# A change to a kernel

A Trainium2 kernel in raw Bass. Each change is traced through the code before it is run; then its result is given, and at the end why.

## The inputs

From the reference program:

~~~python
D_MODEL = 1024
BATCH = 1
SEQ = 256
DEPTH = 1
GRID_W = 64
D_MIX = D_MODEL
D_CONV = D_MIX // 2
D_ATTN = D_MIX - D_CONV
HEAD_DIM = 64
N_HEADS = D_ATTN // HEAD_DIM
CONV_WIDTH = 31
NA_ROWS = 8
NA_COLS = 16
D_FF = -(-8 * D_MODEL // (3 * 256)) * 256
D_IN = 2 * D_CONV + 3 * D_ATTN
EPS = 1e-6
DEPTH_2 = 2
CHUNK = 64
ATTN_WIDTH = D_MODEL // 2
ATTN_HEADS = ATTN_WIDTH // HEAD_DIM
ROPE_DIM = HEAD_DIM // 4
ROPE_THETA = 500000.0
IDX_HEADS = 4
IDX_DIM = 64
IDX_SCALE = (IDX_DIM ** -0.5) * (IDX_HEADS ** -0.5)
TOPK_MAX = 256
QBLOCK = 64
CONV_WIDTH_2 = D_MODEL // 2
CONV_GROUPS = 8
CONV_K = 3
N_BRANCH = 2
MLP_HIDDEN = 4 * D_MODEL
PROJ_SIZES = (ATTN_WIDTH, ATTN_WIDTH, ATTN_WIDTH, IDX_HEADS * IDX_DIM, IDX_DIM, IDX_HEADS,
              CONV_WIDTH_2, CONV_WIDTH_2, CONV_WIDTH_2, N_BRANCH * D_MODEL)
IN_COLS = sum(PROJ_SIZES)
_drawn_inputs = setup_inputs
def setup_inputs(seed=0):
    out = dict(first_inputs(seed))
    for name, value in second_inputs(seed + 1).items():
        if name != "x":
            out[name + "_2"] = value
    return out
def setup_inputs(seed=0):
    import zlib
    import numpy as np
    out = dict(_drawn_inputs(seed))
    spreads = {}
    factors = {'q_norm_g': 5.871,
     'k_norm_g': 7.095,
     'conv_ln_g': 2.86,
     'conv_ln_b': 3.057,
     'norm_final_2': 23.686,
     'rpb': 7.03,
     'norm2_g': 4.217,
     'norm_mix_2': 3.178,
     'norm_mlp_2': 9.408}
    for name, (base, spread) in spreads.items():
        noise = np.random.default_rng([zlib.crc32(name.encode()), seed]).standard_normal(out[name].shape)
        drawn = base * np.exp(spread * noise) if base else spread * noise
        out[name] = __import__('jax').numpy.asarray(drawn.astype(out[name].dtype))
    for name, factor in factors.items():
        out[name] = (out[name] * factor).astype(out[name].dtype)
    return out
~~~

## The kernel

This version passes the check below. Parts that the changes do not touch are left out, as marked.

~~~python
from contextlib import ExitStack, contextmanager
import numpy as np
import concourse.bass as bass
from concourse import mybir
F32 = mybir.dt.float32
F32R = mybir.dt.float32r
ALU = mybir.AluOpType
ACT = mybir.ActivationFunctionType
AX_X = mybir.AxisListType.X
P = 128
D = 1024
T = 256
NT = T // P
KD = D // P
HEADS, DH = 8, 64
DA = HEADS * DH
KA = DA // P
GRID_W, NA_ROWS, NA_COLS = 64, 8, 16
GRID_ROWS = T // GRID_W
TAPS = 31
RPB_COLS = 2 * NA_COLS - 1
HALF_W = GRID_W // NT
# ... lines 23 to 32 stand in the diff
LAYERS = 2
IDX_HEADS = 4
CHUNK, TOPK = 64, 64
CONV_K = 3
ROPE_HALF = 8
EPS = 1e-6
SCALE = DH ** -0.5
IDX_SCALE = (64 ** -0.5) * (IDX_HEADS ** -0.5)
OUTSIDE = -1e30
NOT_ADMISSIBLE = -1e38
TAKEN = -3e38
COLS = 256
UNIT = 2048
# ... lines 46 to 54 left out
L_TOKEN_COLS = [IQ0, 0, DA, 2 * DA]
L_COLS = [CC0, CC0 + 256, CH0, CH0 + 256, CB0, CB0 + 256] + [G0 + COLS * i for i in range(8)]
A_COLS = [512, 0, 768, 256]
A_TOKEN_COLS = [1024, 1536, 2048]
# ... lines 59 to 62 left out
L_FIRST = 8
# ... lines 64 to 67 left out
SHIFTS = 4
SHIFT_CH = P // SHIFTS
TAP_SETS = (TAPS + SHIFTS - 1) // SHIFTS
SHIFTED = SHIFTS * (TAP_SETS - 1) + T
GROUPS = KA * SHIFTS
HALF_GROUPS = GROUPS // 2
DVE_SETS = 4
DVE_TAPS = 2 * DVE_SETS * SHIFTS
# ... lines 76 to 87 left out
class Chain:
    def __init__(self, eng, sem):
        self.eng, self.sem, self.n, self.run = eng, sem, 0, 0
    def link(self, ins):
        self.n += 1
        ins.then_inc(self.sem, 1)
        self.eng.wait_ge(self.sem, self.n + self.run)
    def link_apart(self, ins, scratch):
        self.link(ins)
        self.eng.memset(scratch, 0.0)
    @contextmanager
    def loop(self, turns, per):
        with self.eng.Fori(0, turns) as i:
            n, run = self.n, self.run
            self.run = run + per * i
            yield i
            assert self.n - n == per, (self.n - n, per)
            self.n, self.run = n + per * turns, run
def build(nc, d):
    w_in = d["w_in"][0].rearrange("(k p) n -> p k n", p=P)
    w_out = d["w_out"][0].rearrange("(k p) n -> p k n", p=P)
    w_gate = d["w_gate"][0].rearrange("(k p) n -> p k n", p=P)
    w_up = d["w_up"][0].rearrange("(k p) n -> p k n", p=P)
# ... lines 111 to 122 stand in the diff
        def sb(name, shape, dt=F32):
            return ctx.enter_context(nc.sbuf_tensor(name, shape, dt))
        def sem(name):
            return ctx.enter_context(nc.semaphore(name))
        raw = sb("raw", [P, RING, UNIT])
        whi = sb("whi", [P, SPLIT, UNIT], F32R)
        wlo = sb("wlo", [P, SPLIT, UNIT], F32R)
        x = sb("x", [P, NT, D])
        xn = sb("xn", [P, 4, 512])
        uhl = sb("uhl", [P, KD, 2 * T], F32R)
        mhi = sb("mhi", [P, KD, T], F32R)
        mlo = sb("mlo", [P, KD, T], F32R)
        big = sb("big", [P, 16, T])
        qtok = sb("qtok", [P, NT, DA])
        ktok = sb("ktok", [P, NT, DA])
# ... lines 138 to 142 left out
        cu = sb("cu", [P, KA, T + 2 * PAD + 1])
        y = sb("y", [P, KA, T])
        cB = sb("cB", [P, KA, T])
        ident = sb("ident", [P, P])
# ... lines 147 to 154 left out
        ss = sb("ss", [P, 16])
        sd = sb("sd", [P, 16])
        rn = sb("rn", [P, 16])
        mx = sb("mx", [P, 4, NT])
        nmx = sb("nmx", [P, 4, NT])
        den = sb("den", [P, 4, NT])
        rden = sb("rden", [P, 4, NT])
        rni = sb("rni", [P, NT])
        rnb = sb("rnb", [P, T])
        m8 = sb("m8", [P, 8])
        apart = sb("apart", [P, 1])
# ... lines 166 to 172 stand in the diff
        xnt = xn[:].rearrange("p (t a) b -> p t (a b)", t=NT)
        expo = [xn[:, b, :].rearrange("p (t k) -> p t k", t=NT) for b in range(4)]
        grid_expo = [xn[:, b, :].rearrange("p (t r c) -> p t r c", t=NT, r=GRID_ROWS) for b in range(4)]
        iqtok = y[:, 0:2, :]
        iktok = y[:, 2, :].rearrange("p (t c) -> p t c", t=NT)
        iqT = prob[:, 0, :].rearrange("p (c t) -> p c t", c=2)
        ikT = prob[:, 1, 0:T]
        cC = qtok[:].rearrange("p a (b t) -> p (a b) t", t=T)
        cH = ktok[:].rearrange("p a (b t) -> p (a b) t", t=T)
        lnsq, lne = cC, cH
        lnsd, lnr = xn[:, 0, 0:T], xn[:, 1, 0:T]
        gfin = qT[:].rearrange("p a b -> p (a b)")
# ... lines 185 to 193 stand in the diff
        rq = itmp[:, 2, 0:16]
        kcol = itmp[:, 1, 0:DVE_SETS * SHIFTS * KA]
# ... lines 196 to 202 stand in the diff
        S_BANK, O_BANK = (acc[0], acc[1]), acc[3]
        MU, VAR, CONV_BANK = col[1], col[2], (acc[2], acc[3], col[2], col[0])
        landed = [sem(f"landed{i}") for i in range(RING)]
        w_hi = sem("w_hi")
        w_lo = sem("w_lo")
        used = sem("used")
        x_in = [sem(f"x_in{h}") for h in range(2)]
        a_low = sem("a_low")
        a_sum = sem("a_sum")
        half_in = sem("half_in")
        half_hi = sem("half_hi")
# ... lines 214 to 228 stand in the diff
        sq_done = sem("sq_done")
        sd_done = sem("sd_done")
        u_ps = sem("u_ps")
        u_hi = sem("u_hi")
        u_lo = sem("u_lo")
        evac = sem("evac")
        fevac = sem("fevac")
        flow = sem("flow")
        rn_ok = sem("rn_ok")
        diag_ok = sem("diag_ok")
        rb_ps = sem("rb_ps")
# ... lines 240 to 246 left out
        qk_ps = sem("qk_ps")
# ... lines 248 to 263 left out
        shift_in = sem("shift_in")
# ... lines 265 to 316 left out
        def rotate(eng, link, v, nh, tmp):
# ... lines 318 to 325 left out
            link(eng.tensor_tensor(x1s, x1, sin, ALU.mult))
# ... lines 327 to 329 left out
            return 4 * k + i - 3
        def turned(k, i, c):
            return 8 * k + 2 * i + c // 2 + 1
        def quarter_bank(i, c, layer):
            pair = ((acc[0], col[2]), (acc[2], col[3]), (acc[1], col[0] if layer else acc[0]),
                    (acc[3], col[1] if layer else acc[2]))[i]
            return pair[c // 2][:, c % 2 * P:c % 2 * P + P]
        def first_bank(f):
            return (acc + [col[2], col[3]] + acc)[f][:, 0:T]
        def chunk_count(k, i, c):
            return 16 * k + 4 * i + c + 1
# ... lines 341 to 349 stand in the diff
            return buf[:, 2 * s:2 * s + 2, :]
        def first_block(a):
            return isinstance(a, int) and a == 0
        def feature_dst(j):
            return (cC, cH, cB)[(j - 8) // 2][:, 2 * (j % 2):2 * (j % 2) + 2, :] if j < 14 else \
                big[:, 2 * (j - 14):2 * (j - 14) + 2, :]
        def turned_probs(a, h, kt, t0, t1):
            if first_block(a):
                at, bank = kt * T, (acc[2], col[3])[h % 2]
            elif h % 2 == 0:
                at, bank = kt * T, acc[2]
            else:
                at, bank = (T, acc[3]) if kt == 0 else (T - P, acc[2])
            return bank[:, at + t0 * P:at + t1 * P]
        def logits(h):
            return big[:, 2 * h:2 * h + 2, :].rearrange("p a b -> p (a b)")
        def keys(a, t):
            return T if first_block(a) else P * (t + 1)
        block = ctx.enter_context(nc.Block())
        @block.sync
        def _(sp):
            def load(u, src, size=UNIT, free=...):
                free = u if free is ... else free
                if free is not None and not (isinstance(u.turns, int) and u.st < RING):
                    sp.wait_ge(w_lo, free.upto(RING))
                dst = raw[:, u.slot, 0:size].rearrange("p (k n) -> p k n", n=src.shape[-1])
                sp.dma_start(dst, src).then_inc(landed[u.slot], 16)
            for h in range(2):
                cs = slice(h * 512, h * 512 + 512)
                sp.dma_start(x[:, :, cs], d["x"][0].rearrange("(t p) n -> p t n", p=P)[:, :, cs]).then_inc(x_in[h], 16)
            first = w_in[:, :, A_COLS[0]:A_COLS[0] + COLS]
            into = raw[:, 0, :].rearrange("p (k n) -> p k n", n=COLS)
            sp.dma_start(into[:, 0:KD // 2, :], first[:, 0:KD // 2, :]).then_inc(half_in, 16)
# ... lines 383 to 396 stand in the diff
            def taps_of(w, n):
                return bass.AP(tensor=d["params"].tensor, offset=(G_N + w * KA) * P,
                               ap=[[SHIFTS * KA * P, n], [SHIFT_CH, GROUPS], [1, SHIFT_CH]])
            for j in range(1, A_OUT):
                if j < len(A_COLS):
                    load(a_unit(j), w_in[:, :, A_COLS[j]:A_COLS[j] + COLS])
                else:
                    h, at = j % 2, A_TOKEN_COLS[j // 2 - 2]
                    load(a_unit(j), w_in[:, 4 * h:4 * h + 4, at:at + DA])
                if j == 1:
                    for s in range(SHIFTS):
                        n = (TAPS - s + SHIFTS - 1) // SHIFTS
                        sp.dma_start(krow[0:GROUPS * n, SHIFT_CH * s:SHIFT_CH * s + SHIFT_CH], taps_of(s, n)).then_inc(taps_in, 16)
                    sp.dma_start(crow, d["params"][G_N:G_N + DVE_SETS * SHIFTS * KA, :]).then_inc(taps_in, 16)
                    sp.dma_start(krow[GROUPS * (TAP_SETS - 1):GROUPS * TAP_SETS, SHIFT_CH * (SHIFTS - 1):P], taps_of(TAPS - 1, 1))\
# ... lines 412 to 428 stand in the diff
                if i == 0:
                    shift_store(1)
                if i == 1:
                    shift(1)
            load(a_unit(A_FF), w_gate[:, :, 0:COLS])
            load(a_unit(A_FF + 1), w_up[:, :, 0:COLS])
            with sp.Fori(0, LOOPS) as i:
                for q in range(2):
                    at = i * (2 * COLS) + (1 + q) * COLS
                    load(a_unit(A_FF + 2 + 3 * q, i), w_gate[:, :, bass.ds(at, COLS)])
                    load(a_unit(A_FF + 3 + 3 * q, i), w_up[:, :, bass.ds(at, COLS)])
                    load(a_unit(A_FF + 4 + 3 * q, i), w_down[:, bass.ds(i * 4 + 2 * q, 2), :])
            load(a_unit(A_UNITS - 1), w_down[:, 2 * FF_BLOCKS - 2:2 * FF_BLOCKS, :])
            with sp.Fori(0, LAYERS) as l:
                def of(w):
                    return w[:, bass.ds(l, 1)].rearrange("p l k n -> p (l k) n")
                for j in range(L_CONV):
                    h, at = j % 2, (L_TOKEN_COLS[j // 2] if j < L_FIRST else L_COLS[j - L_FIRST])
                    if j < L_FIRST:
                        n = IDXW if j < 2 else DA
                        load(l_unit(l, j), of(w_in2)[:, 4 * h:4 * h + 4, at:at + n], KD // 2 * n,
                             None if j == 2 else l_unit(l, 2 if j == 1 else j))
                    else:
                        load(l_unit(l, j), of(w_in2)[:, :, at:at + COLS])
                for at, w in ((L_CONV, w_conv2), (L_ATTN, w_attn2)):
                    for i in range(4):
                        load(l_unit(l, at + i), of(w)[:, :, COLS * i:COLS * i + COLS], KA * COLS)
                for i in range(4):
                    load(l_unit(l, L_MIX + i), of(w_mix2)[:, 2 * i:2 * i + 2, :])
                load(l_unit(l, L_MLP), of(w_mup2)[:, :, 0:COLS])
                with sp.Fori(0, LOOPS) as i:
                    for q in range(3):
                        load(l_unit(l, L_MLP + 1 + 2 * q, i), of(w_mup2)[:, :, bass.ds(i * (3 * COLS) + (1 + q) * COLS, COLS)])
                        load(l_unit(l, L_MLP + 2 + 2 * q, i), of(w_mdown2)[:, bass.ds(i * 6 + 2 * q, 2), :])
                load(l_unit(l, L_UNITS - 1), of(w_mdown2)[:, 2 * MLP_BLOCKS - 2:2 * MLP_BLOCKS, :])
            sp.wait_ge(w_lo, A_UNITS + LAYERS * L_UNITS - 2)
            sp.dma_start(gfin, d["norm_final_2"].partition_broadcast(P)).then_inc(gfin_in, 16)
            for t, h, ready in ((0, 1, fin), (0, 0, fin_act), (1, 1, fin)):
                sp.wait_ge(ready, t + 1)
                cs = slice(h * 512, h * 512 + 512)
                sp.dma_start(d["out"][0, t * P:(t + 1) * P, cs], xnt[:, t, cs]).then_inc(out_done, 16)
            sp.wait_ge(out_done, 2 * 16 * NT)
        @block.tensor
        def _(pe):
# ... lines 473 to 476 left out
            def token_half(u, h, banks, n=DA, k=None, between=None):
                wh, wl = (w[:, u.buf, 0:KD // 2 * n].rearrange("p (k n) -> p k n", n=n) for w in (whi, wlo))
                pe.wait_ge(w_hi, u.upto())
# ... lines 480 to 512 left out
            def wide_features(u, n, between=None):
                pe.wait_ge(w_hi, u.upto())
# ... lines 515 to 520 left out
            def wide_features_after(k, u, n):
                pe.wait_ge(w_hi, u.upto())
# ... lines 523 to 531 left out
            def first_features(u):
                for h in range(2):
                    pe.wait_ge((half_hi, w_hi)[h], 1)
# ... lines 535 to 558 left out
            def turn_quarter(k, i, layer=False):
                t, h = QUARTERS[i]
                pe.wait_ge(x_new, quarter_count(k, i))
                for c in range(4):
# ... lines 563 to 565 left out
                    tr = pe.transpose(quarter_bank(i, c, layer), x[:, t, f * P:f * P + P], ident[:])
                    if c % 2:
                        tr.then_inc(u_ps, 1)
            def last_rows(parts, k=None, ready=None, layer=False):
                for i, (t, h) in enumerate(FINAL if k is None else QUARTERS):
                    tok, cs = slice(t * P, t * P + P), slice(h * 512, h * 512 + 512)
                    for n, (u, hi_in, lo_in) in enumerate(parts):
# ... lines 573 to 600 left out
            def parameter_transposes():
                pe.wait_ge(par_in, 16)
                pe.transpose(col[0][:, 0:G_N], grow[0:G_N, :], ident[0:G_N, 0:G_N]).then_inc(par_ps, 1)
            def tap_transposes():
                pe.wait_ge(taps_in, 16 * (SHIFTS + 2))
                pe.transpose(acc[2][:, 0:TAP_SETS * GROUPS], krow[:], ident[:])
                n = DVE_SETS * SHIFTS * KA
                pe.transpose(acc[2][:, P:P + n], crow, ident[0:n, 0:n]).then_inc(kx_ps, 1)
            def turn(tok, n, by_halves=False):
                for b in range(2):
                    bank = acc[2 * n + b]
                    for c in range(2):
                        for t in range(NT):
                            f = 2 * b + c
                            out = bank[:, c * T + t * P:c * T + t * P + P]
                            if by_halves:
                                out = bank[:, c * T:c * T + T].rearrange("d (h r c) -> d r h c", h=NT, r=GRID_ROWS)[:, 2 * t:2 * t + 2, :, :]
                            tr = pe.transpose(out, tok[:, t, f * P:f * P + P], ident[:])
                    tr.then_inc(qk_ps, 1)
            def score_pair(a, p):
                pe.wait_ge(qk_T, 4 * a + 4)
                if p >= 1:
                    pe.wait_ge(s_max, HEADS * a + 2 * p)
                for t in range(NT):
                    n = keys(a, t)
                    for e in range(2):
                        off = DH * e
                        mm = pe.matmul(S_BANK[e][:, t * T:t * T + n], qT[off:off + DH, p, t * P:t * P + P],
                                       kT[off:off + DH, p, 0:n], start=True, stop=True)
                        if t == NT - 1:
# ... lines 631 to 649 stand in the diff
                pe.wait_ge(p_ok, HEADS * a + h + 1)
                if h >= 2:
                    pe.wait_ge(p_T, HEADS * a + h - 1)
                for kt in range(NT):
                    for t in range(NT):
                        if kt * P >= keys(a, t):
                            continue
                        tr = pe.transpose(turned_probs(a, h, kt, t, t + 1), expo[h % 4][:, t, kt * P:kt * P + P], ident[:])
                tr.then_inc(p_ps, 1)
            def value_pair(a, p):
                pe.wait_ge(p_T, HEADS * a + 2 * p + 2)
                if p >= 1:
                    pe.wait_ge(o_lo, HEADS // 2 * a + p)
                for kt in range(NT):
                    t0 = 0 if kt * P < keys(a, 0) else P
                    for e in range(2):
                        off, h = DH * e, 2 * p + e
                        probs = prob[:, e, kt * T + t0:kt * T + T]
                        if first_block(a):
                            probs = probs.rearrange("k (t r c) -> k r t c", t=NT, r=GRID_ROWS)
# ... lines 670 to 673 left out
            pe.wait_ge(consts, 4)
            keep_warm(WARM_START)
            parameter_transposes()
            for f in range(KD):
# ... lines 678 to 681 left out
                for t in range(NT):
                    tr = pe.transpose(first_bank(f)[:, t * P:t * P + P], x[:, t, f * P:f * P + P], ident[:])
                tr.then_inc(u_ps, 1)
            def convolve(c):
                first = DVE_SETS if c < 2 else 0
                for g in range(first, TAP_SETS):
                    for q in range(SHIFTS):
                        mm = pe.matmul(CONV_BANK[c][SHIFT_CH * q:SHIFT_CH * q + SHIFT_CH, 0:T], kst[2 * (c % 2) + q // 2][:, g, q % 2, :],
                                       shifted[:, SHIFTS * (c % 2) + q, SHIFTS * g:SHIFTS * g + T], start=g == first, stop=g == TAP_SETS - 1)
                mm.then_inc(conv_ps, 1)
            for j in range(A_OUT):
# ... lines 693 to 714 left out
                if j == 7:
                    pe.wait_ge(kst_ok, 1)
                    pe.wait_ge(shift_in, 16 * 2 * SHIFTS)
                    convolve(0)
                    convolve(1)
                if j == 7 or j == 8:
# ... lines 721 to 724 left out
                    turn((qtok, ktok)[n], n, n == 0)
# ... lines 726 to 732 left out
            for p in range(HEADS // 2 - 1):
# ... lines 734 to 738 left out
                if p == 0:
                    pe.wait_ge(kst_ok, 2)
                    pe.wait_ge(shift_in, 2 * 16 * 2 * SHIFTS)
# ... lines 742 to 762 left out
            def conv_rows(i):
                pe.wait_ge(w_hi, a_unit(A_OUT + 2 + i).upto())
# ... lines 765 to 789 left out
            for l in range(LAYERS):
                k = 2 + 2 * l
                for j in range(L_CONV):
# ... lines 793 to 806 left out
                    if j == 3:
                        pe.wait_ge(idx_tok, 2 * l + 2)
                        for c in range(2):
                            for t in range(NT):
                                pe.transpose(acc[0][:, c * T + t * P:c * T + t * P + P],
                                             iqtok[:, t, c * P:c * P + P], ident[:])
                        for t in range(NT):
                            tr = pe.transpose(acc[1][:, t * P:t * P + P], iktok[:, t, :], ident[:])
# ... lines 815 to 826 left out
                    if j == 6:
                        pe.wait_ge(lgt_sb, IDX_HEADS * l + IDX_HEADS)
                        pe.wait_ge(rope_tok, 2 * l + 1)
                        turn(qtok, 0)
                    if j == 7:
                        pe.wait_ge(rope_tok, 2 * l + 2)
                        turn(ktok, 1)
# ... lines 834 to 886 left out
        def _(act):
            chain = Chain(act, act_chain)
            def split(u, size=UNIT):
# ... lines 890 to 892 left out
                act.activation(whi[:, u.buf, 0:size], raw[:, u.slot, 0:size], ACT.Copy).then_inc(w_hi, 1)
            def raw_hi(k, gain, at, middle=None, layer=False):
                for i, (t, h) in enumerate(QUARTERS):
                    if i == 2 and middle:
                        middle()
                    for c in range(4):
# ... lines 899 to 901 left out
                        act.activation(uhi[:, f, t * P:t * P + P], quarter_bank(i, c, layer), ACT.Copy,
                                       scale=gain[:, at + f:at + f + 1]).then_inc(u_hi, 1)
            def squares(k):
# ... lines 905 to 909 left out
                for t in range(NT):
                    junk = xnt[:, t, :] if isinstance(k, int) and k == 0 else big[:, 4 * t:4 * t + 4, :].rearrange("p a b -> p (a b)")
# ... lines 912 to 918 left out
            def exps(a, h):
                act.wait_ge(s_max, HEADS * a + h + 1)
                for t in range(NT):
                    p = grid_probs(h, t) if first_block(a) else expo[h % 4][:, t, 0:keys(a, t)]
                    act.activation(p, p, ACT.Exp, bias=nmx[:, h % 4, t:t + 1], accum_out=den[:, h % 4, t:t + 1]).then_inc(s_exp, 1)
            def copy_probs(a, h):
                act.wait_ge(p_ps, HEADS * a + (h if first_block(a) else h // 2 * 2 + 1) + 1)
                if h >= 2:
                    act.wait_ge(o_ps, HEADS * a + h - 1)
                if first_block(a):
# ... lines 929 to 940 left out
            def copy_turned(a, n, dst, gain=1.0):
                for b in range(2):
                    act.wait_ge(qk_ps, 4 * a + 2 * n + b + 1)
# ... lines 944 to 951 left out
            def split_half(h):
                cs = slice(h * UNIT // 2, h * UNIT // 2 + UNIT // 2)
                act.wait_ge((half_in, landed[0])[h], 16)
                act.activation(whi[:, 0, cs], raw[:, 0, cs], ACT.Copy).then_inc((half_hi, w_hi)[h], 1)
# ... lines 956 to 961 left out
            act.wait_ge(consts, 4)
# ... lines 963 to 974 left out
            for j in range(A_OUT):
                u = a_unit(j)
                n = (j - 6) // 2
                if j == 6 or j == 8:
                    act.wait_ge(evac, j // 2 - 2)
                    act.activation(xn[:, 0:2, :], (qtok, ktok)[n][:], ACT.Square).then_inc(qsq, 1)
# ... lines 981 to 995 left out
                if j == 0:
                    act.wait_ge(kx_ps, 1)
                    act.activation(kx[:], acc[2][:, 0:TAP_SETS * GROUPS], ACT.Copy).then_inc(kx_sb, 1)
                    act.activation(kcol, acc[2][:, P:P + DVE_SETS * SHIFTS * KA], ACT.Copy).then_inc(kx_sb, 1)
# ... lines 1000 to 1004 left out
                elif j in (5, 7, 9):
# ... lines 1006 to 1009 left out
                    evacuate_tokens(u, j // 2, (qtok, ktok, vtok)[j // 2 - 2])
# ... lines 1011 to 1084 left out
            for l in range(LAYERS):
# ... lines 1086 to 1093 left out
                for j in range(L_CONV):
# ... lines 1095 to 1122 left out
                    elif j in (3, 5, 7):
                        evacuate_tokens(u, j // 2 + 1, (qtok, ktok, vtok)[j // 2 - 1])
                    elif j >= L_FIRST:
                        act.wait_ge(used, u.upto())
                        if j in (8, 10):
                            act.wait_ge(qk_ps, 4 * (1 + l) + j - 6)
# ... lines 1129 to 1135 left out
                for j in range(L_CONV, L_MLP):
# ... lines 1137 to 1143 left out
                    if j < L_MIX:
                        f = 2 * (j - L_CONV) + (KD if j < L_ATTN else -KD)
                        act.activation(big[:, f:f + 2, :], big[:, f:f + 2, :], ACT.Sigmoid).then_inc(gate_ok, 1)
                    if j > L_ATTN and j <= L_MIX:
                        i = j - L_ATTN - 1
                        act.wait_ge(merge_rd, 8 * l + 4 + i + 1)
                        act.activation(uhi[:, 2 * i:2 * i + 2, :], big[:, 2 * i:2 * i + 2, :], ACT.Copy).then_inc(g_hi, 1)
# ... lines 1151 to 1175 left out
            def final_square(i):
                t, h = FINAL[i]
                act.wait_ge(x_new, quarter_count(last, i))
                act.activation(big[:, 2 * i:2 * i + 2, :].rearrange("p a b -> p (a b)"), x[:, t, h * 512:h * 512 + 512], ACT.Square,
# ... lines 1180 to 1201 left out
        def _(dve):
            chain = Chain(dve, dve_chain)
            link = chain.link
            def split(u, size=UNIT):
                dve.wait_ge(w_hi, u.upto())
                dve.tensor_tensor(wlo[:, u.buf, 0:size], raw[:, u.slot, 0:size], whi[:, u.buf, 0:size].bitcast(F32),
                                  ALU.subtract).then_inc(w_lo, 1)
            def split_part(u, h):
                cs = slice(h * UNIT // 2, h * UNIT // 2 + UNIT // 2)
                dve.wait_ge(w_hi, u.upto())
                ins = dve.tensor_tensor(wlo[:, u.buf, cs], raw[:, u.slot, cs], whi[:, u.buf, cs].bitcast(F32), ALU.subtract)
# ... lines 1213 to 1226 left out
            def raw_norm(k, gain, at, unit, scaled, middle=None, layer=False):
                def lo(i):
                    t, h = QUARTERS[i]
                    tok = slice(t * P, t * P + P)
                    for c in range(4):
# ... lines 1232 to 1234 left out
                        dve.scalar_tensor_tensor(ulo[:, f, tok], quarter_bank(i, c, layer),
                                                 gain[:, at + f:at + f + 1], uhi[:, f, tok].bitcast(F32),
# ... lines 1237 to 1244 left out
                if unit:
                    residual(k, 3, unit, scaled)
                if middle:
                    middle()
                lo(2)
                lo(3)
            def inverse(count):
                dve.wait_ge(sd_done, count)
                link(dve.reciprocal(rn[:, 0:NT], sd[:, 0:NT]))
                for t in range(NT):
                    out = dve.tensor_scalar(diag[:, t, :], ident[:], rn[:, t:t + 1], float(DA), ALU.mult, ALU.mult)
# ... lines 1256 to 1261 stand in the diff
                for t in range(NT):
                    n = keys(a, t)
                    out, scores, add = expo[h % 4][:, t, 0:n], S_BANK[h % 2][:, t * T:t * T + n], wk[:, t, 0:n]
                    if first_block(a):
                        out, add = grid_probs(h, t), bias(t, h)
                        scores = S_BANK[h % 2][:, t * NKEYS:t * NKEYS + NKEYS].rearrange("p (r c) -> p r c", r=GRID_ROWS)
                    ins = dve.tensor_tensor_reduce(out, scores, add, 1.0, OUTSIDE * 1e6, ALU.add, ALU.max, mx[:, h % 4, t:t + 1])
                    if t == NT - 1:
                        link(ins)
                dve.tensor_scalar(nmx[:, h % 4, :], mx[:, h % 4, :], -1.0, None, ALU.mult).then_inc(s_max, 1)
            def softmax_norm(a, h):
                dve.wait_ge(s_exp, NT * (HEADS * a + h + 1))
                link(dve.reciprocal(rden[:, h % 4, :], den[:, h % 4, :]))
                for t in range(NT):
# ... lines 1276 to 1278 left out
                    if t == 0:
                        link(ins)
# ... lines 1281 to 1285 left out
            def split_half(h):
                cs = slice(h * UNIT // 2, h * UNIT // 2 + UNIT // 2)
                dve.wait_ge((half_hi, w_hi)[h], 1)
                dve.tensor_tensor(wlo[:, 0, cs], raw[:, 0, cs], whi[:, 0, cs].bitcast(F32), ALU.subtract)\
                    .then_inc((half_lo, w_lo)[h], 1)
            def conv_taps():
                n = 0
                for w in range(DVE_SETS * SHIFTS):
                    for c in range(2):
# ... lines 1295 to 1297 left out
                        if w == 0:
                            ins = dve.tensor_scalar(y[:, c, :], cu[:, c, 0:T], tap,
                                                    gcol[:, G_DWB + c:G_DWB + c + 1], ALU.mult, ALU.add)
                        else:
                            ins = dve.scalar_tensor_tensor(y[:, c, :], cu[:, c, w:w + T], tap, y[:, c, :],
# ... lines 1303 to 1315 left out
            def gated(i):
# ... lines 1317 to 1320 left out
                dve.tensor_tensor(cu[:, 2 * i:2 * i + 2, PAD:PAD + T], vtok[:, 1, :].rearrange("p (c t) -> p c t", c=2),
                                  rnb[:].unsqueeze(1).broadcast_to([P, 2, T]), ALU.mult).then_inc(glu, 1)
                dve.wait_ge(glu, i + 1)
            def tap_stationaries(half):
                if half == 0:
                    dve.wait_ge(kx_sb, 1)
                    dve.wait_ge(consts, 4)
                    for s in range(SHIFTS):
                        at = slice(SHIFT_CH * s, SHIFT_CH * s + SHIFT_CH)
                        ins = dve.tensor_copy(mask32[at, :], ident[at, at])
                    link(ins)
                kxv = kx[:].rearrange("p (g r) -> p g r", r=GROUPS)
                for n, out in enumerate(kst):
                    r = HALF_GROUPS * half + 2 * n
                    g = 0 if half else DVE_SETS
                    shape = [P, TAP_SETS - g, 2, SHIFT_CH]
                    ins = dve.tensor_tensor(out[:, g:TAP_SETS, :, :], kxv[:, g:TAP_SETS, r:r + 2].unsqueeze(3).broadcast_to(shape),
                                            mask32.unsqueeze(1).unsqueeze(1).broadcast_to(shape), ALU.mult)
                link(ins)
                for n, out in enumerate(kst):
                    ins = dve.memset(out[SHIFT_CH * (SHIFTS - 1):P, TAP_SETS - 1, :, :], 0.0)
# ... lines 1342 to 1350 left out
            def channel_sum(src, dst):
                link(dve.tensor_tensor(dst[:, 0:2, :], src[:, 0:2, :], src[:, 2:4, :], ALU.add))
                dve.tensor_tensor(dst[:, 2, :], dst[:, 0, :], dst[:, 1, :], ALU.add).then_inc(ln_sum, 1)
            def norm_probs(h):
                dve.wait_ge(s_exp, NT * (h + 1))
                link(dve.reciprocal(rden[:, h % 4, :], den[:, h % 4, :]))
# ... lines 1357 to 1359 left out
            dve.memset(zeros[:], 0.0).then_inc(consts, 1)
            dve.memset(eps[:], EPS).then_inc(consts, 1)
            dve.memset(ones[:], 1.0 / DA).then_inc(consts, 1)
            link(dve.memset(cu[:], 0.0))
# ... lines 1364 to 1374 left out
            for j in range(A_OUT):
# ... lines 1376 to 1390 left out
                if j in (6, 8):
                    n = (j - 6) // 2
                    tok = (qtok, ktok)[n][:].rearrange("p t (h d) -> p (t h) d", d=DH)
# ... lines 1394 to 1397 left out
                    link(dve.reciprocal(rq, sd[:]))
# ... lines 1399 to 1402 left out
                if j == 1:
                    tap_stationaries(0)
                if j == 2:
                    dve.wait_ge(kx_sb, 2)
                for _ in range(TAPS_AT[j]):
                    next(taps)
                if j == 7:
                    conv_evac(0)
                    conv_evac(1)
                if j == 8:
                    tap_stationaries(1)
# ... lines 1414 to 1420 stand in the diff
            for p in range(HEADS // 2):
                for e in range(2):
                    h = 2 * p + e
                    if h != HEADS - 2:
                        norm_probs(h)
                    if h + 2 < HEADS:
                        softmax_max(0, h + 2)
                if p == 0:
                    split(a_unit(A_OUT + 1))
                if p == 3:
                    dve.wait_ge(ln_sq, 2)
# ... lines 1432 to 1454 left out
            link(dve.reciprocal(lnr[:, 0:P], lnsd[:, 0:P]))
            o_split(0, 3)
            link(dve.reciprocal(lnr[:, P:T], lnsd[:, P:T]))
# ... lines 1458 to 1514 left out
            link(swish(0, 1))
# ... lines 1516 to 1531 left out
            for l in range(LAYERS):
                n0 = A_TOKENS + L_TOKENS * l
                def feature_evac(j):
# ... lines 1535 to 1538 left out
                    link(dve.tensor_tensor(dst, wide[(j + 1) % 2][:, :, 0:T], dst, ALU.add))
# ... lines 1540 to 1546 left out
                for j in range(L_CONV):
# ... lines 1548 to 1555 left out
                    if j == 1:
                        dve.wait_ge(evac, n0 + 1)
                        rotate(dve, link, iqtok.rearrange("p t (h d) -> p t h d", d=64), IDX_HEADS, itmp).then_inc(idx_tok, 1)
                        dve.wait_ge(idx_tok, 2 * l + 1)
                    if j == 2:
                        link(rotate(dve, link, iktok[:, :, 0:64].rearrange("p t (h d) -> p t h d", d=64), 1, itmp))
                        dve.tensor_copy(iktok[:, :, 64:128], iktok[:, :, 0:64]).then_inc(idx_tok, 1)
                    if j == 5:
                        for h in range(IDX_HEADS):
                            dve.wait_ge(lgt_sb, IDX_HEADS * l + h + 1)
                            for t in range(NT):
                                n = P * (t + 1)
                                out, lgt, wt = wk[:, t, 0:n], logits(h)[:, P + t * P:P + t * P + n], iw[:, t, h:h + 1]
                                if h == 0:
                                    link(dve.tensor_scalar(out, lgt, wt, None, ALU.mult))
                                else:
                                    link(dve.scalar_tensor_tensor(out, lgt, wt, out, ALU.mult, ALU.add))
                        dve.memset(wk[0:CHUNK, 0, CHUNK:P], NOT_ADMISSIBLE)
                        dve.memset(wk[:, 0, P:T], 0.0)
                        link(dve.memset(wk[0:CHUNK, 1, P + CHUNK:T], NOT_ADMISSIBLE))
# ... lines 1576 to 1580 left out
                    if j == 12:
                        dve.tensor_scalar(wk[:], wk[:], -2e38, OUTSIDE, ALU.is_ge, ALU.mult).then_inc(mask_ok, 1)
# ... lines 1583 to 1588 left out
                for j in range(L_CONV, L_MLP):
# ... lines 1590 to 1596 left out
                    if L_ATTN < j <= L_MIX:
# ... lines 1598 to 1600 left out
                        dve.tensor_tensor(ulo[:, f, :], big[:, f, :], uhi[:, f, :].bitcast(F32), ALU.subtract)\
                            .then_inc(g_lo, 1)
                    if j < L_ATTN:
                        i = j - L_CONV
                        g = big[:, KD + 2 * i:KD + 2 * i + 2, :]
# ... lines 1606 to 1608 left out
                    elif j < L_MIX:
                        i = j - L_ATTN
                        m = big[:, 2 * i:2 * i + 2, :]
                        dve.wait_ge(gate_ok, 8 * l + 4 + i + 1)
                        dve.wait_ge(used, l_unit(l, j).upto())
                        link(dve.tensor_tensor(m, col[(i + 2) % 4][:].rearrange("p (c t) -> p c t", c=2), m, ALU.mult))
                        dve.tensor_tensor(m, m, big[:, KD + 2 * i:KD + 2 * i + 2, :], ALU.add).then_inc(merge_rd, 1)
                raw_norm(3 + 2 * l, lg, LG_MLP, l_unit(l, L_MLP - 1), False)
                def square(s, n, count):
                    h = mlp_h[s].rearrange("p (c t) -> p c t", c=2)
                    dve.wait_ge(ff_act, count)
                    link(dve.tensor_tensor(h, wide[n][:, :, 0:T], h, ALU.add))
# ... lines 1621 to 1636 left out
                link(dve.tensor_scalar(sd[:, 0:NT], ss[:, 0:NT], 1.0 / D, EPS, ALU.mult, ALU.add))
                link(dve.reciprocal(rn[:, 0:NT], sd[:, 0:NT]))
# ... lines 1639 to 1658 left out
                if i == 2:
                    row_factor(0)
            row_part(1)
            scaled_half(0)
            row_factor(1)
            scaled_half(1)
        @block.gpsimd
        def _(pool):
            chain = Chain(pool, pool_chain)
            link = chain.link
            tmp = [rtmp[:, 0:2, :].rearrange("p a b -> p (a b)"), rtmp[:, 2:4, :].rearrange("p a b -> p (a b)")]
# ... lines 1670 to 1691 stand in the diff
                for n, tok in enumerate((qtok, ktok)):
                    pool.wait_ge(evac, n0 + 2 + n)
                    rotate(pool, link, tok[:].rearrange("p t (h d) -> p t h d", d=DH), HEADS, rtmp).then_inc(rope_tok, 1)
                    pool.wait_ge(rope_tok, 2 * l + n + 1)
                pool.wait_ge(lg_ok, l + 1)
                pool.wait_ge(fevac, A_FEATURES + L_FEAT * l + 4)
                link(pool.tensor_tensor(cu[:, :, CONV_K - 1:CONV_K - 1 + T], cC, cH, ALU.mult))
                for w in range(CONV_K):
                    for c in range(KA):
                        tap = lg[:, LG_CONV + w * KA + c:LG_CONV + w * KA + c + 1]
                        out = y[:, c, :] if w == 0 else tmp[c % 2]
                        link(pool.tensor_tensor(out, cu[:, c, w:w + T], tap.broadcast_to([P, T]), ALU.mult))
                        if w:
                            link(pool.tensor_tensor(y[:, c, :], y[:, c, :], out, ALU.add))
# ... lines 1706 to 1711 left out
_MATRICES = ["x", "w_in", "rpb", "w_out", "w_gate", "w_up", "w_down", "w_in_2", "w_attn_out_2", "w_conv_out_2",
# ... lines 1713 to 1717 left out
def parameter_rows(inputs):
# ... lines 1719 to 1721 left out
    first = [rows(inputs[name]) for name in ("norm1_g", "norm2_g", "dw_bias", "conv_ln_g", "conv_ln_b")]
    layers = [rows(inputs[name][l]) for l in range(LAYERS) for name in ("norm_mix_2", "norm_mlp_2", "conv_w_2")]
    return np.concatenate(first + qk + layers + [rows(inputs["dw_kernel"])])
def kernel(**inputs):
# ... lines 1726 to 1729 left out
    for name in _MATRICES:
        a = np.ascontiguousarray(inputs[name])
        arrays[f"in_{name}"] = a
        d[name] = nc.dram_tensor(f"in_{name}", a.shape, F32, kind="ExternalInput").ap()
    arrays["in_rope"] = rope_table()
    d["rope"] = nc.dram_tensor("in_rope", arrays["in_rope"].shape, F32, kind="ExternalInput").ap()
    arrays["in_params"] = parameter_rows(inputs)
    d["params"] = nc.dram_tensor("in_params", arrays["in_params"].shape, F32, kind="ExternalInput").ap()
    d["out"] = nc.dram_tensor("out", (1, T, D), F32, kind="ExternalOutput").ap()
    d["skew"] = nc.dram_tensor("skew", (HEADS, 2 * GRID_ROWS - 1, GRID_W, GRID_W), F32).ap()
    build(nc, d)
    return run(nc, [arrays], core_ids=[0]).results[0]["out"]
~~~

## The check

Each version is built for the chip and then run in the instruction-level simulator with its race detector on. The run must end, and the outputs must be finite and agree with the reference within bounds. A version can fail by a data race, a semaphore race, a deadlock, NaN or inf, wrong values, a read of memory that it has not written, or a refusal by the build. The simulator fills memory that was never written with NaN and refuses most reads of bytes that still belong to an earlier tile. The race detector takes semaphore waits and drains, with what follows from them, as order. Queue order serves between TensorE's matmuls and transposes, except in the row-tile case below; on another engine it does not order a compute instruction's write after an earlier compute instruction's read, whatever the distance. It also counts as data races, when nothing orders them, two engines on one PSUM bank and 32-partition quadrant, reads included; two matmuls from different row tiles of one tiling mode into one bank and quadrant; and two Pool instructions in which different Q7 cores both read or both write the same 16 partitions, the cores being counted from each operand's start partition. A wait on an engine's compute instruction covers its earlier compute instructions. Most reads of SBUF or PSUM bytes last written under another tensor's name are refused, padding included.

## Change 1, to the kernel above

~~~diff
--- before.py
+++ after.py
@@ -23,10 +23,16 @@
 KEY_COLS = HALF_W + NA_COLS // 2
 KEY_STEP = GRID_W - KEY_COLS
 NKEYS = GRID_ROWS * KEY_COLS
-BIAS_BACK = HALF_W - KEY_STEP
-BIAS_RUN = (GRID_ROWS - 1) * RPB_COLS + KEY_COLS + BIAS_BACK
-BIAS_ROW = BIAS_RUN + 1
-SKEW_RUN = BIAS_RUN + (GRID_ROWS - 1) * RPB_COLS
+SHIFTS_FREE = KEY_STEP + 1
+LEFT = NA_COLS // 2
+RIGHT = NA_COLS // 2 - 1
+TABLE_ROWS = LEFT + SHIFTS_FREE + RIGHT
+STEPS = 2 * GRID_ROWS - 1
+TABLE_ROW = STEPS * KEY_COLS
+STRIP = KEY_STEP + TABLE_ROW
+TABLE_AT = HEADS * STRIP
+TABLE_SIZE = TABLE_AT + HEADS * TABLE_ROWS * TABLE_ROW
+BIAS_HEADS = 3
 PAD = TAPS // 2
 D_FF = 2816
 D_MLP = 4096
@@ -111,12 +117,14 @@
     w_down = d["w_down"][0].rearrange("(k p) n -> p k n", p=P)
     def per_layer(name):
         return d[name].rearrange("l (k p) n -> p l k n", p=P)
-    skewed = bass.AP(tensor=d["skew"].tensor, offset=0,
-                     ap=[[HALF_W * SKEW_RUN, HEADS], [SKEW_RUN, HALF_W], [1, SKEW_RUN]])
+    table_fill = bass.AP(tensor=d["skew"].tensor, offset=0, ap=[[TABLE_SIZE // P, P], [1, TABLE_SIZE // P]])
+    def strips(at, dims):
+        return bass.AP(tensor=d["skew"].tensor, offset=at, ap=[[STRIP, HEADS]] + dims)
+    def table(at, dims):
+        return bass.AP(tensor=d["skew"].tensor, offset=TABLE_AT + at, ap=[[TABLE_ROWS * TABLE_ROW, HEADS]] + dims)
     half_cu = T + 2 * PAD + 1
     rows_cu = 2 * half_cu
-    scratch = [bass.AP(tensor=d["skew"].tensor, offset=at, ap=[[rows_cu, P], [half_cu, 2], [1, half_cu]])
-               for at in (HEADS * HALF_W * SKEW_RUN, HEADS * HALF_W * SKEW_RUN + P * rows_cu)]
+    scratch = bass.AP(tensor=d["skew"].tensor, offset=TABLE_SIZE, ap=[[rows_cu, P], [half_cu, 2], [1, half_cu]])
     w_in2, w_attn2, w_conv2 = per_layer("w_in_2"), per_layer("w_attn_out_2"), per_layer("w_conv_out_2")
     w_mix2, w_mup2, w_mdown2 = per_layer("w_mix_out_2"), per_layer("w_mlp_up_2"), per_layer("w_mlp_down_2")
     with ExitStack() as ctx:
@@ -166,7 +174,6 @@
         eps = sb("eps", [P, 1])
         qg = sb("qg", [P, 1])
         zeros = sb("zeros", [P, 512], mybir.dt.bfloat16)
-        ident16 = sb("ident16", [P, P], mybir.dt.bfloat16)
         rtmp = sb("rtmp", [P, 4, NT * HEADS * ROPE_HALF])
         itmp = sb("itmp", [P, 4, NT * IDX_HEADS * ROPE_HALF])
         uhi, ulo = uhl[:, :, 0:T], uhl[:, :, T:2 * T]
@@ -185,9 +192,9 @@
         ff_e = [xn[:, 0, :], xn[:, 1, :]]
         ff_h = [xn[:, 2, :], xn[:, 3, :]]
         diag = rtmp[:, 0:2, :]
-        spread = big[:].rearrange("p a b -> p (a b)")[:, HEADS * BIAS_ROW:HEADS * BIAS_ROW + HALF_GROUPS * SHIFTED]
-        mask_at = HEADS * BIAS_ROW + HALF_GROUPS * SHIFTED
-        wmask = big[:].rearrange("p a b -> p (a b)")[:, mask_at:mask_at + NT * NKEYS // 2].bitcast(mybir.dt.bfloat16)            .rearrange("p (t r c) -> p t r c", t=NT, r=GRID_ROWS)
+        spread_at = BIAS_HEADS * NT * NKEYS
+        spread = big[:].rearrange("p a b -> p (a b)")[:, spread_at:spread_at + HALF_GROUPS * SHIFTED]
+        outside = spread[:, 0:TABLE_SIZE // P]
         shifted = spread.rearrange("p (r x) -> p r x", r=HALF_GROUPS)
         mask32 = itmp[:, 0, 0:SHIFT_CH]
         crow = qtok[0:DVE_SETS * SHIFTS * KA, 0, 0:P]
@@ -196,7 +203,8 @@
         kst = [v.rearrange("p a b -> p (a b)").rearrange("p (g r m) -> p g r m", g=TAP_SETS, r=2)
                for v in (cB[:, 0:2, :], cB[:, 2:4, :], wk[:], rtmp[:])]
         mlp_h = [xn[:, 0, :], xn[:, 1, :], xn[:, 2, :]]
-        bias_run = big[:].rearrange("p a b -> p (a b)")[:, 0:HEADS * BIAS_ROW].rearrange("p (h x) -> p h x", h=HEADS)
+        bias_tab = [v.rearrange("p a b -> p (a b)")[:, 0:n * NT * NKEYS].rearrange("p (h t x) -> p h t x", h=n, t=NT)
+                    for v, n in ((big[:], BIAS_HEADS), (qtok[:], BIAS_HEADS), (ktok[:], HEADS - 2 * BIAS_HEADS))]
         acc = [ctx.enter_context(nc.psum_tensor(f"acc{i}", [P, 512], F32)) for i in range(4)]
         wide = [ctx.enter_context(nc.psum_tensor(f"wide{i}", [P, 2, 512], F32)) for i in range(2)]
         col = [wide[i // 2][:, i % 2, :] for i in range(4)]
@@ -214,15 +222,17 @@
         half_lo = sem("half_lo")
         par_in = sem("par_in")
         rope_in = sem("rope_in")
-        skew_in = sem("skew_in")
+        outside_ok = sem("outside_ok")
+        fill_out = sem("fill_out")
+        strips_in = sem("strips_in")
+        table_in = sem("table_in")
         shift_out = sem("shift_out")
-        bias_in = sem("bias_in")
+        bias_in = [sem(f"bias_in{g}") for g in range(3)]
         gfin_in = sem("gfin_in")
         out_done = sem("out_done")
         consts = sem("consts")
         par_ps = sem("par_ps")
         par_sb = sem("par_sb")
-        wmask_ok = sem("wmask_ok")
         edges_ok = sem("edges_ok")
         acc_ok = sem("acc_ok")
         x_new = sem("x_new")
@@ -341,9 +351,7 @@
         def feature_count(k, f):
             return chunk_count(k, 1 + 2 * (f // 4), f % 4)
         def bias(t, h):
-            at = BIAS_BACK if t == 0 else 0
-            first = bias_run[:, h, at:at + 1]
-            return bass.AP(tensor=first.tensor, offset=first.offset, ap=[first.ap[0], [RPB_COLS, GRID_ROWS], [1, KEY_COLS]])
+            return bias_tab[h // BIAS_HEADS][:, h % BIAS_HEADS, t, :].rearrange("p (r c) -> p r c", r=GRID_ROWS)
         def grid_probs(h, t):
             return grid_expo[h % 4][:, t, :, KEY_STEP * t:KEY_STEP * t + KEY_COLS]
         def mid(buf, s):
@@ -383,14 +391,18 @@
             sp.dma_start(into[:, KD // 2:KD, :], first[:, KD // 2:KD, :]).then_inc(landed[0], 16)
             def shift_store(half):
                 sp.wait_ge(glu, half + 1)
-                sp.dma_start(scratch[half], cu[:, 2 * half:2 * half + 2, :]).then_inc(shift_out, 16)
+                if half:
+                    sp.wait_ge(shift_in, 16 * 2 * SHIFTS)
+                sp.dma_start(scratch, cu[:, 2 * half:2 * half + 2, :]).then_inc(shift_out, 16)
             def shift(half):
                 sp.wait_ge(shift_out, 16 * (half + 1))
                 if half:
                     sp.wait_ge(conv_ps, 2)
+                else:
+                    sp.wait_ge(fill_out, 16)
                 for s in range(SHIFTS):
                     for c in range(2):
-                        src = bass.AP(tensor=d["skew"].tensor, offset=scratch[half].offset + c * half_cu + s,
+                        src = bass.AP(tensor=d["skew"].tensor, offset=TABLE_SIZE + c * half_cu + s,
                                       ap=[[rows_cu, SHIFT_CH], [SHIFT_CH * rows_cu, SHIFTS], [1, SHIFTED]])
                         sp.dma_start(shifted[SHIFT_CH * s:SHIFT_CH * s + SHIFT_CH, SHIFTS * c:SHIFTS * c + SHIFTS, :], src)\
                             .then_inc(shift_in, 16)
@@ -412,17 +424,8 @@
                         .then_inc(taps_in, 16)
                 if j == 8:
                     shift_store(0)
-                    rh, rw = d["rpb"].shape[2:]
-                    runs = bass.AP(tensor=d["rpb"].tensor, offset=(NA_ROWS - GRID_ROWS) * rw + NA_COLS - 1 - BIAS_BACK,
-                                   ap=[[rh * rw, HEADS], [-1, HALF_W], [1, SKEW_RUN]])
-                    sp.dma_start(skewed, runs).then_inc(skew_in, 16)
                 if j == 9:
                     shift(0)
-                    sp.wait_ge(skew_in, 16)
-                    for r in range(GRID_ROWS):
-                        at = (GRID_ROWS - 1 - r) * RPB_COLS
-                        sp.dma_start(bias_run[HALF_W * r:HALF_W * r + HALF_W, :, 0:BIAS_RUN],
-                                     skewed[:, :, at:at + BIAS_RUN].rearrange("h q x -> q h x")).then_inc(bias_in, 16)
                     sp.dma_start(rope[:], d["rope"].rearrange("(t p) n -> p t n", p=P)).then_inc(rope_in, 16)
             for i, r in enumerate(A_OUT_ROWS):
                 load(a_unit(A_OUT + i), w_out[:, 2 * r:2 * r + 2, :])
@@ -631,19 +634,15 @@
                             mm.then_inc(s_ps, 1)
             def grid_scores(p):
                 if p == 0:
-                    pe.wait_ge(wmask_ok, 4 * GRID_ROWS + 1)
                     pe.wait_ge(qk_T, 4)
                 else:
                     pe.wait_ge(s_max, 2 * p)
-                for e in range(2):
-                    pe.matmul(S_BANK[e][:, 0:NT * NKEYS], ident16[:], wmask.rearrange("p t r c -> p (t r c)"),
-                              start=True, stop=False)
                 for t in range(NT):
                     for e in range(2):
                         at = slice(DH * e, DH * e + DH)
                         k = kT[at, p, :].rearrange("d (r c) -> d r c", r=GRID_ROWS)[:, :, KEY_STEP * t:KEY_STEP * t + KEY_COLS]
                         mm = pe.matmul(S_BANK[e][:, t * NKEYS:t * NKEYS + NKEYS], qT[at, p, t * P:t * P + P], k,
-                                       start=False, stop=t == NT - 1)
+                                       start=True, stop=True)
                         if t == NT - 1:
                             mm.then_inc(s_ps, 1)
             def turn_probs(a, h):
@@ -1256,6 +1255,8 @@
                 out.then_inc(diag_ok, 1)
             def softmax_max(a, h):
                 dve.wait_ge(s_ps, HEADS * a + h + 1)
+                if first_block(a) and h % BIAS_HEADS == 0:
+                    dve.wait_ge(bias_in[h // BIAS_HEADS], 16 * NT * GRID_ROWS)
                 if h >= 4:
                     dve.wait_ge(p_ps, HEADS * a + h - 3)
                 dve.memset(apart[:], 0.0)
@@ -1414,7 +1415,6 @@
                     dve.wait_ge(conv_sb, 2)
                     for _ in range(LATE_TAPS):
                         next(taps)
-            dve.wait_ge(bias_in, 16 * GRID_ROWS)
             softmax_max(0, 0)
             softmax_max(0, 1)
             split(a_unit(A_OUT))
@@ -1670,22 +1670,44 @@
             link(pool.memset(ident[:], 0.0))
             pool.affine_select(out=ident[:], in_=ident[:], compare_op=ALU.not_equal, fill=1.0, base=0,
                                pattern=[[-1, P]], channel_multiplier=1).then_inc(consts, 1)
-            link(pool.memset(wmask, 0.0))
-            half = NA_COLS // 2
-            for r in range(GRID_ROWS):
-                left, right = (wmask[HALF_W * r:HALF_W * r + HALF_W, t, :, :] for t in range(NT))
-                for i, (v, c0, c1, base, step) in enumerate(((left, 0, KEY_STEP, half, 1), (left, NA_COLS, KEY_COLS, half - 1 - NA_COLS, -1),
-                                              (right, 0, KEY_STEP, 0, 1), (right, 0, KEY_COLS, NA_COLS - 1, -1))):
-                    pool.affine_select(out=v[:, :, c0:c1], in_=v[:, :, c0:c1], compare_op=ALU.is_ge, fill=OUTSIDE, base=base,
-                                       pattern=[[0, GRID_ROWS], [step, c1 - c0]], channel_multiplier=-step).then_inc(wmask_ok, 1)
-                    pool.wait_ge(wmask_ok, 4 * r + i + 1)
-            pool.wait_ge(consts, 4)
-            pool.tensor_copy(ident16[:], ident[:]).then_inc(wmask_ok, 1)
+            pool.memset(outside, OUTSIDE).then_inc(outside_ok, 1)
+            rh, rw = d["rpb"].shape[2:]
+            def rpb(cols, dims):
+                return bass.AP(tensor=d["rpb"].tensor, offset=(NA_ROWS - GRID_ROWS) * rw + cols, ap=[[rh * rw, HEADS]] + dims)
+            steps, window = [rw, STEPS], [1, NA_COLS]
+            pool.wait_ge(outside_ok, 1)
+            pool.wait_ge(w_hi, 2)
+            pool.dma_start(table_fill, outside).then_inc(fill_out, 16)
+            pool.wait_ge(fill_out, 16)
+            pool.dma_start(strips(KEY_STEP, [[KEY_COLS, STEPS], window]), rpb(RIGHT, [steps, window])).then_inc(strips_in, 16)
+            for m in range(LEFT):
+                pool.dma_start(table(m * TABLE_ROW, [[KEY_COLS, STEPS], window]), rpb(NA_COLS - 1 - m, [steps, window])).then_inc(table_in, 16)
+            for m in range(RIGHT):
+                pool.dma_start(table((LEFT + SHIFTS_FREE + m) * TABLE_ROW + KEY_STEP, [[KEY_COLS, STEPS], window]),
+                               rpb(RIGHT - 1 - m, [steps, window])).then_inc(table_in, 16)
+            pool.wait_ge(strips_in, 16)
+            pool.dma_start(table(LEFT * TABLE_ROW, [[TABLE_ROW, SHIFTS_FREE], [1, TABLE_ROW]]),
+                           strips(KEY_STEP, [[-1, SHIFTS_FREE], [1, TABLE_ROW]])).then_inc(table_in, 16)
+            pool.wait_ge(table_in, 16 * (LEFT + RIGHT + 1))
+            def bias_load(group):
+                h0, out = group * BIAS_HEADS, bias_tab[group]
+                for r in range(GRID_ROWS):
+                    for t in range(NT):
+                        src = bass.AP(tensor=d["skew"].tensor,
+                                      offset=TABLE_AT + h0 * TABLE_ROWS * TABLE_ROW + t * LEFT * TABLE_ROW + (GRID_ROWS - 1 - r) * KEY_COLS,
+                                      ap=[[TABLE_ROW, HALF_W], [TABLE_ROWS * TABLE_ROW, out.shape[1]], [1, NKEYS]])
+                        load = pool.dma_start(out[HALF_W * r:HALF_W * r + HALF_W, :, t, :], src)
+                        load.then_inc(bias_in[group], 16)
+            bias_load(0)
+            pool.wait_ge(qk_ps, 2)
+            bias_load(1)
             pool.wait_ge(qss, 2)
             for t in range(NT):
                 edge = slice(KEY_COLS, GRID_W) if t == 0 else slice(0, KEY_STEP)
                 pool.memset(xn[:].rearrange("p b (t r c) -> p b t r c", t=NT, r=GRID_ROWS)[:, :, t, :, edge], 0.0)\
                     .then_inc(edges_ok, 1)
+            pool.wait_ge(qk_ps, 4)
+            bias_load(2)
             pool.wait_ge(rope_in, 16)
             with chain.loop(LAYERS, POOL_LINKS) as l:
                 n0 = A_TOKENS + L_TOKENS * l
~~~

### Trace

1. Hunks in order.
 - Constants: bias run/row sizes go; a bias table in DRAM `skew` is sized.
 - APs: `skewed` goes; `table_fill`, `strips`, `table` come; the two `scratch` areas become one.
 - `ident16` goes.
 - `spread` moves inside `big`; `outside` aliases its front; `wmask` goes.
 - `bias_tab` lies in `big`, `qtok`, `ktok`.
 - Semaphores: `outside_ok`, `fill_out`, `strips_in`, `table_in`, three `bias_in`; `skew_in` and `wmask_ok` go.
 - `bias()` reads the table.
 - `shift_store`/`shift` gain waits.
 - SP bias loads go.
 - `grid_scores` loses its mask matmul.
 - `softmax_max` waits per group; the single DVE wait goes.
 - Pool builds the table and loads it.

2. Sizes. KEY_COLS=40, KEY_STEP=24, NKEYS=160, SHIFTS_FREE=25, LEFT=8, RIGHT=7, TABLE_ROWS=40, STEPS=7, TABLE_ROW=280, STRIP=304, TABLE_AT=2432, TABLE_SIZE=2432+89600=92032=128·719. So `table_fill` covers it exactly. `half_cu`=287, `rows_cu`=574; scratch ends at 92032+73472=165504, while `skew` holds 8·7·64·64=229376. In `big`, `spread_at`=960 and 960+8·284=3232 of 4096; `outside` is 960..1678. `bias_tab` takes 960 of 1024 in `qtok` and 640 of 1024 in `ktok`. Everything is in bounds, and SBUF shrinks by `ident16`.

3. Are the table values right? The rpb base row is 4; step s holds row 4+s, with s = key row − query row + 3.
 - The load offset `(GRID_ROWS - 1 - r) * KEY_COLS` gives s=3−r at key row 0. At r=0 it reads 120..279, at r=3 it reads 0..159.
 - Left edge, q=m<8: window starts at 0, rpb column 15−m; the code has `NA_COLS - 1 - m`.
 - Interior: start q−8, rpb column 7; the code has `rpb(RIGHT,...)`.
 - Right edge, q=57+m: start 48, relative 24, column 63−q=6−m; the code has `RIGHT - 1 - m` at `+ KEY_STEP`.
 
 The values agree with a clamped 16-column window.

4. Interior rows. Row 8+i copies strip[24−i .. 303−i]. The window of step s sits in the strip at 24+40s, so it lands at i+40s; i=24 ends at 40 in its block, without spill. The first index is 0 at i=24 and the last is 303 at i=0, inside 304. For t=0, q is rows 0..31; for t=1, q=32 is row 8 (`t * LEFT`), start 0 relative to key 24: 32−8−24=0. q=56 is row 32, q=57 is row 33, q=63 is row 39. All rows are written.

5. Is the DRAM sequence ordered? Pool waits `outside_ok` 1 before the fill and `fill_out` 16 before any window. The strip copy waits `strips_in` 16. `table_in` gets 8+7+1=16 DMAs and Pool waits for 16·16, the full sum. The Trainium skill's DMA page says only the full count means the data landed; each of these waits is for the full sum. The windows go to disjoint elements: left rows 0..7, right rows 33..39, interior 8..32, and strips below 2432. Unfilled bytes are never read, since the fill wrote every one.

6. `outside` against `shifted`: the same bytes of `big`. SP writes `shifted` in `shift(0)` after `sp.wait_ge(fill_out, 16)`, when the DMA has finished reading. `shift(1)` comes later and still waits `conv_ps` 2. This is what closes the reuse.

7. One scratch area. Half 0 issues 4·2=8 DMAs, so `shift_in` is 128 when all have read; `shift_store(1)` waits `16 * 2 * SHIFTS`=128 before overwriting. Half 1 shifts wait `shift_out` 32. The last source index is 3+284=287, inside `half_cu`. SP is not caught in a cycle: half 0's shifts need `fill_out`, which needs `w_hi` 2, which needs units 0 and 1, loaded much earlier on SP.

8. Early use of `big`. The memset of 960..1678 runs at the start, and `bias_load(0)` fills 0..959 possibly earlier than the old load at j==9. The visible phase-A scratch includes `xnt` for `squares(0)`, `qtok` for `crow`, `itmp` for `kcol` and `mask32`. Apart from `shifted`, no other printed line uses `big` there; the A-feature evacuation is left out.

9. `qtok` for group 1. Earlier accesses: ACT evacuation and Square, DVE normalisation, then PE `turn(qtok)`. Pool waits `qk_ps` 2, the two increments of that turn. PE's own waits chain back through DVE and ACT, as the square's sum feeds the norm that precedes the turn. `crow` was read by an earlier PE transpose. For `ktok`, `qk_ps` 4 does the same.

10. Later writers: `lnsq, lne = cC, cH` are `qtok` and `ktok`. Heads 3–5 are read through `softmax_max(0, 5)`, issued at p=1, e=1; heads 6, 7 at p=2. Does a layer-norm write come sooner? On DVE the printed loop has nothing at p≤2 but the split and softmax; `ln_sq` is waited at p==3, after all bias reads. On ACT, where the `lnsq` squares probably run, the lines are left out. If they follow `exps(0, 5)`, which waits `s_max` 6, they are ordered; the printed text neither shows nor contradicts that. This stays open as the main risk.

11. Group counts. Each group issues 4·2=8 DMAs; DVE waits 16·2·4=128 at h=0, 3, 6. Calls come in order 0,1,2,...,7, so each group is waited before its first head. In the layer loop `first_block(a)` is False, so no wait is made there.

12. Deadlock on Pool? `bias_load(1)` needs the q turn, the edges need `qss` 2, `bias_load(2)` needs the k turn. None of those needs a bias load: q and k normalisation lie in the A loop, before `softmax_max(0, 0)`, and the convolution needs only `fill_out`, given earlier. `edges_ok` still precedes the last load. No cycle appears.

13. `grid_scores`. Each matmul is now its own group with `start=True`. The PSUM page says a second `first_mm` clears bits, not data, so t=1's start leaves t=0's columns 0..159 intact, and nothing accumulates on them. e=0 uses rows 0–63 into acc[0], e=1 rows 64–127 into acc[1]: different row tiles never share a bank. Reuse is held by `qk_T` 4 and `s_max` 2p. `wmask_ok` covered only the removed mask and `ident16`; the PE reads `ident` after `consts` 4.

14. Softmax arithmetic. Score plus −1e30 is finite; each row has 4·16 inside keys, so the max is ordinary and masked terms become 0. The edge columns outside the 40 are still zeroed by Pool. `bias()` has shape [128,4,40], matching `scores` and `out`; one operand is in PSUM, which DVE permits.

15. Weighing. Index arithmetic, counts and DRAM ordering all close. The riskiest new access is the bias in `qtok`/`ktok`, filled after `pool.wait_ge(qk_ps, 2)` and `pool.wait_ge(qk_ps, 4)` and read before DVE's p==3 work; the unseen ACT squares into `lnsq` could make a race. The forecast is a pass, with a data race as the leading alternative.

Verdict before the run: it passes the check (chance of passing: 73 in 100).

### Result

The version passed the check.

## Why change 1 passed

A near version failed with a semaphore race:

~~~text
SemaphoreRace: DVE (I-6953) waits for semaphore $123 bias_in >= 128, which can be met by Pool (I-8636) (incremented it to 16), Pool (I-8637) (incremented it to 32), Pool (I-8638) (incremented it to 48), Pool (I-8639) (incremented it to 64), Pool (I-8640) (incremented it to 80), Pool (I-8641) (incremented it to 96), Pool (I-8642) (incremented it to 112), Pool (I-8643) (incremented it to 128) and also by Pool (I-8652) (incremented it to 256), Pool (I-8657) (incremented it to 272), Pool (I-8658) (incremented it to 288), Pool (I-8659) (incremented it to 304), Pool (I-8660) (incremented it to 320), Pool (I-8661) (incremented it to 336), Pool (I-8662) (incremented it to 352), Pool (I-8663) (increm [cut]
~~~

From that version to this one:

~~~diff
--- before.py
+++ after.py
@@ -228,5 +228,5 @@
         table_in = sem("table_in")
         shift_out = sem("shift_out")
-        bias_in = sem("bias_in")
+        bias_in = [sem(f"bias_in{g}") for g in range(3)]
         gfin_in = sem("gfin_in")
         out_done = sem("out_done")
@@ -1257,5 +1257,5 @@
                 dve.wait_ge(s_ps, HEADS * a + h + 1)
                 if first_block(a) and h % BIAS_HEADS == 0:
-                    dve.wait_ge(bias_in, 16 * NT * GRID_ROWS * (h // BIAS_HEADS + 1))
+                    dve.wait_ge(bias_in[h // BIAS_HEADS], 16 * NT * GRID_ROWS)
                 if h >= 4:
                     dve.wait_ge(p_ps, HEADS * a + h - 3)
@@ -1698,5 +1698,5 @@
                                       ap=[[TABLE_ROW, HALF_W], [TABLE_ROWS * TABLE_ROW, out.shape[1]], [1, NKEYS]])
                         load = pool.dma_start(out[HALF_W * r:HALF_W * r + HALF_W, :, t, :], src)
-                        load.then_inc(bias_in, 16)
+                        load.then_inc(bias_in[group], 16)
             bias_load(0)
             pool.wait_ge(qk_ps, 2)
~~~

The easiest thing to break was the count that gates each bias group. Pool issues three groups of 2·4 = 8 loads, 16 each, and nothing in Pool's stream waits for one group's loads to land before the next group is issued; `pool.wait_ge(qk_ps, 2)` concerns the PE's reads of `qtok`.

What keeps it right is `load.then_inc(bias_in[group], 16)` paired with `dve.wait_ge(bias_in[h // BIAS_HEADS], 16 * NT * GRID_ROWS)`: 128 is the full sum of one semaphore that only that group's eight loads raise.

The near version put all 24 loads on one `bias_in` and waited for 128, 256 and 384. The message shows the 128 wait (DVE I-6953, likely head 0) met by Pool I-8636 to I-8643, and also by I-8652 and I-8657 onward; the list is cut. The checker's rule is that different increments must not be able to meet one wait. The Trainium skill's DMA page gives the same hazard: when DMAs in flight share a semaphore, a later DMA's early engine completions can fill the count before an earlier one has landed. On a chip head 0 could then read an unfinished bias (not run).

The kernel before the change also used one `bias_in`, but its single wait, `16 * GRID_ROWS`, was the sum of all four loads.

The trace in hindsight. Step 11 decided it, partly: it checked 8 loads, 128 and heads 0, 3, 6, but not why each group needs its own semaphore, the point on which the near version failed. Step 5 stated the full-count rule for the table's own waits; step 11 made the same count for the bias loads without naming that rule.

Step 7 is false: "The last source index is 3+284=287, inside `half_cu`". The last index is 3+283 = 286; 287 is the length of `half_cu`, so an index of 287 would lie outside it.

Steps 8 and 10 rested on left-out lines: the A-feature evacuation, and ACT's probable squares into `lnsq`. The pass settles both doubts for the simulator, which found no race there, and not for the chip.

To carry over. When one batch of DMAs with one final wait is split into groups with a wait each, check that every wait is the full sum of a semaphore no other in-flight group raises; a partial running total on a semaphore shared by in-flight groups does not identify the group that landed.
